# A change to a kernel

A Trainium2 kernel in raw Bass. Each change is traced through the code before it is run; then its result is given, and at the end why.

## The inputs

From the reference program:

~~~python
D_MODEL = 1024
BATCH = 1
SEQ = 256
DEPTH = 1
HEAD_DIM = 64
MOBA_HEADS = 8
MOBA_BLOCK = 256
MOBA_TOPK = 3
MOBA_Q_CHUNK = 16
SWA_Q_HEADS = 8
SWA_KV_HEADS = 2
SWA_WINDOW = 128
MEM_LEN = 256
XATTN_HEADS = 4
XATTN_HEAD_DIM = 128
N_GROUPS = 4
EXPERTS_PER_GROUP = 8
EXPERT_TOPK = 2
D_EXPERT = 256
RMS_EPS = 1e-6
NEG = -1e30
MOBA_WIDTH = MOBA_HEADS * HEAD_DIM
SWA_Q_WIDTH = SWA_Q_HEADS * HEAD_DIM
SWA_KV_WIDTH = SWA_KV_HEADS * HEAD_DIM
IN_SPLITS = (MOBA_WIDTH, MOBA_WIDTH, MOBA_WIDTH,
             SWA_Q_WIDTH, SWA_KV_WIDTH, SWA_KV_WIDTH,
             D_MODEL, D_MODEL)
IN_WIDTH = sum(IN_SPLITS)
kernel_name = "hybrid_moba_swa_gated_hiermoe"
_drawn_inputs = setup_inputs
def setup_inputs(seed: int = 0) -> dict:
    key = jax.random.key(seed)
    ks = jax.random.split(key, 24)
    L, D = DEPTH, D_MODEL
    f32 = jnp.float32
    nrm = lambda k, shape, fan_in: jax.random.normal(k, shape, f32) * (fan_in ** -0.5)
    gain = lambda k, shape: 1.0 + 0.02 * jax.random.normal(k, shape, f32)
    return {
        "x": jax.random.normal(ks[0], (BATCH, SEQ, D), f32),
        "mem": jax.random.normal(ks[1], (BATCH, MEM_LEN, D), f32),
        "mix_norm_g": gain(ks[2], (L, D)),
        "w_in": nrm(ks[3], (L, D, IN_WIDTH), D),
        "moba_out_w": nrm(ks[4], (L, MOBA_WIDTH, D), MOBA_WIDTH),
        "swa_out_w": nrm(ks[5], (L, SWA_Q_WIDTH, D), SWA_Q_WIDTH),
        "swa_sinks": 0.5 * jax.random.normal(ks[6], (L, SWA_Q_HEADS), f32),
        "mix_out_w": nrm(ks[7], (L, D, D), D),
        "xattn_norm_g": gain(ks[8], (L, D)),
        "mem_norm_g": gain(ks[9], (L, D)),
        "xattn_wq": nrm(ks[10], (L, D, XATTN_HEADS * XATTN_HEAD_DIM), D),
        "xattn_wkv": nrm(ks[11], (L, D, 2 * XATTN_HEADS * XATTN_HEAD_DIM), D),
        "xattn_wo": nrm(ks[12], (L, XATTN_HEADS * XATTN_HEAD_DIM, D), XATTN_HEADS * XATTN_HEAD_DIM),
        "ffn_norm_g": gain(ks[13], (L, D)),
        "router_group_w": nrm(ks[14], (L, D, N_GROUPS), D),
        "router_group_b": 0.01 * jax.random.normal(ks[15], (L, N_GROUPS), f32),
        "router_expert_w": nrm(ks[16], (L, D, N_GROUPS * EXPERTS_PER_GROUP), D),
        "router_expert_b": 0.01 * jax.random.normal(ks[17], (L, N_GROUPS * EXPERTS_PER_GROUP), f32),
        "expert_w_gate": nrm(ks[18], (L, N_GROUPS, EXPERTS_PER_GROUP, D, D_EXPERT), D),
        "expert_w_up": nrm(ks[19], (L, N_GROUPS, EXPERTS_PER_GROUP, D, D_EXPERT), D),
        "expert_w_down": nrm(ks[20], (L, N_GROUPS, EXPERTS_PER_GROUP, D_EXPERT, D), D_EXPERT),
        "final_norm_g": gain(ks[21], (D,)),
    }
def setup_inputs(seed=0):
    import zlib
    import numpy as np
    out = dict(_drawn_inputs(seed))
    spreads = {}
    factors = {'xattn_norm_g': 8.0,
     'mem_norm_g': 8.0,
     'router_group_b': 200.0,
     'router_expert_b': 42.488,
     'final_norm_g': 20.814,
     'ffn_norm_g': 8.0}
    for name, (base, spread) in spreads.items():
        noise = np.random.default_rng([zlib.crc32(name.encode()), seed]).standard_normal(out[name].shape)
        drawn = base * np.exp(spread * noise) if base else spread * noise
        out[name] = __import__('jax').numpy.asarray(drawn.astype(out[name].dtype))
    for name, factor in factors.items():
        out[name] = (out[name] * factor).astype(out[name].dtype)
    return out
~~~

## The kernel

This version passes the check below. Parts that the changes do not touch are left out, as marked.

~~~python
from contextlib import ExitStack
import concourse.bass as bass
from concourse import mybir
P = 128
class HalvesByK:
    def __init__(self, first, second, each):
        self.parts, self.each = (first, second), each
    def __getitem__(self, index):
        part, k = divmod(index[1], self.each)
        return self.parts[part][(index[0], k, *index[2:])]
def hybrid_layer(nc, x, mem, mix_norm_g, w_in, moba_out_w, swa_out_w, swa_sinks, mix_out_w, xattn_norm_g,
                 mem_norm_g, xattn_wq, xattn_wkv, xattn_wo, ffn_norm_g, router_group_w, router_group_b,
# ... lines 13 to 17 left out
    T, D = x.shape[1], x.shape[2]
    TT, KD = T // P, D // P
    HD, HEADS, WINDOW = 64, 8, 128
    PAIRS = HEADS // 2
    XH = 4
# ... lines 23 to 25 left out
    NG, EPG = expert_w_gate.shape[1], expert_w_gate.shape[2]
    NE, FE = NG * EPG, expert_w_gate.shape[4]
    KF = FE // P
    WIN = 32
    QE = P // WIN
# ... lines 31 to 34 left out
    CW = 256
    HK = 4
# ... lines 37 to 71 left out
    NC, NH = len(kinds), len(halves)
    at = {k: kinds.index(k) for k in kinds}
# ... lines 74 to 78 left out
    def evac_count(c):
        if kinds[c] in ON_DVE:
            return sum(ON_DVE.get(k, 0) for k in kinds[:c + 1])
        held = 1 if at["vx"] <= c < last["vx"] else 0
        return sum(k not in ON_DVE for k in kinds[:c + 1]) - held - (1 if c >= last["vx"] else 0)
    NW, NS = 3, 3
# ... lines 85 to 104 left out
    with ctx:
# ... lines 106 to 110 left out
        def sb(name, shape, dt, offset=None):
            n = 4
            for s in shape[1:]:
                n *= s
            offset = region((n + 31) // 32 * 32) if offset is None else offset
            return nc.alloc_sbuf_tensor_at(name, shape, dt, offset=offset)
# ... lines 117 to 141 left out
        g_first = sb("g_first", [KD, P], F32, sc_at + 512)
        xprob = sb("xprob", [P, XH, TT, T], F32, sc_at)
        w_at = region(NW * HK * CW * 4)
        w_raw = sb("w_raw", [P, NW, HK, CW], F32, w_at)
        spare_at = region(4096)
        ring_at = [region(8192) for _ in range(NS)]
        w_hi = [sb(f"w_hi{b}", [P, HK, CW], F32R, a) for b, a in enumerate(ring_at)]
        w_lo = [sb(f"w_lo{b}", [P, HK, CW], F32R, a + 4096) for b, a in enumerate(ring_at)]
# ... lines 150 to 152 left out
        h2T_hi = sb("h2T_hi", [P, KD, T], F32R, mix_at)
        h2T_lo = sb("h2T_lo", [P, KD, T], F32R, mix_at + 8192)
        oxT_hi = sb("oxT_hi", [P, XH, T], F32R, mix_at)
        oxT_lo = sb("oxT_lo", [P, XH, T], F32R, mix_at + 8192)
        xpT = sb("xpT", [P, 2, 2 * T], F32, mix_at + 4096)
        h3T = [sb(f"h3T{u}", [P, 2, T], F32, mix_at + (4096, 6144, 12288, 14336)[u]) for u in range(4)]
        xres_at = region(8192)
        xres = sb("xres", [P, TT, D], F32, xres_at)
        slot_at += [mem_at, r3, r3 + 8192, r1, r1 + 8192, r2, r2 + 8192, sc_at, w_at, w_at + 8192, *ring_at,
                    mix_at, mix_at + 8192, xres_at]
        assert len(slot_at) == SLOTS and spare_at == w_at + 12288
        assert all(slot_at[s + 1] == slot_at[s] + 8192 for s in range(SLOTS - 1))
        slot_pairs = [sb(f"moe_pair{s}", [P, 4096], F32, slot_at[2 * s]) for s in range(SLOTS // 2)]
        slots = [slot_pairs[s // 2][:, s % 2 * 2048:(s % 2 + 1) * 2048] for s in range(SLOTS)]
        xn_at = region(8192)
        xn = sb("xn", [P, TT, D], F32, xn_at)
# ... lines 169 to 174 stand in the diff
        y1_sb = sb("y1_sb", [P, 512], F32, own + 2048)
        hid = sb("hid", [P, FE], F32, own + 2048)
        hidT = sb("hidT", [P, KF, P], F32, own + 2048)
        selwT = sb("selwT", [P, T], F32, own + 4096)
        sel = sb("sel", [P, TT, QE, WIN], F32, own + 5120)
        dist = sb("dist", [P, 2, SK], F32, own)
        vx = sb("vx", [P, TT, XH * P], F32, own)
        ones = sb("ones", [P, P], F32, own + 3072)
        below = sb("below", [P, P], F32, own + 3584)
        ones_r = sb("ones_r", [P, P], F32R, own + 4096)
        below_r = sb("below_r", [P, P], F32R, own + 4608)
        wrg = sb("wrg", [P, KD, NG + NE], F32, own + 5120)
# ... lines 187 to 197 left out
                    n *= s
                at += (n + 31) // 32 * 32
                assert at <= end
                return nc.alloc_sbuf_tensor_at(name, shape, dt, offset=at - (n + 31) // 32 * 32)
            return tile
        small = packed(own, own + 2048)
        logit = small("logit", [P, TT, NE])
# ... lines 205 to 215 stand in the diff
        wfirst = small("wfirst", [P, TT, NE])
        cmax, over, nover = small("cmax", [P, 1]), small("over", [P, 8]), small("nover", [P, 1])
        wboth, posm = sb("wboth", [P, TT, NE], F32), sb("posm", [P, TT, NE], F32)
        trips = sb("trips", [P, 1], I32)
        ident = sb("ident", [P, P], F32)
        gains_moe = sb("gains_moe", [P, KH, RUN], F32)
        br_all = sb("br_all", [P, NG + NE], F32)
        iota_e = sb("iota_e", [P, NE], F32)
# ... lines 224 to 227 left out
        br = sb("br", [1, NG + NE], F32, mix_at)
# ... lines 229 to 231 left out
        gains = early("gains", [P, 4, KD])
# ... lines 233 to 239 left out
        PJ, SC, PT, PO = ([ctx.enter_context(nc.psum_tensor(f"{n}{i}", [P, 512], F32)) for i in range(2)]
                          for n in ("proj", "score", "probt", "attno"))
        LOGIT, LISTED, COUNTS = SC[0], SC[1], PT[0]
        ACC = ((PO[0], PJ[1]), (PO[1], PT[1]))
        HID_T, SEL_T = PT[0][:, 0:KF * P], SC[1][:, 0:T]
        LAST_UP = PT[0][:, FE:2 * FE]
        LAST_Y1 = (SC[1][:, 0:CW], PT[0][:, 0:CW])
# ... lines 247 to 253 stand in the diff
        mem_in, first_gain_in, gain_in, small_in, wr_in, fin_in, gm_in = (
            sem(n) for n in ("mem_in", "first_gain_in", "gain_in", "small_in", "wr_in", "fin_in", "gm_in"))
        w_first_in, hi_part, lo_part = (sem(n) for n in ("w_first_in", "hi_part", "lo_part"))
        w_in_sem = [sem(f"w_loaded{i}") for i in range(NW)]
        moe_in = [sem(f"moe_loaded{i}") for i in range(SLOTS)]
        ends_in = [sem(f"first_and_last_loaded{c}") for c in range(MOE_CHUNKS)]
        LAST_LANDED = 48
        last_cols_in = sem("last_columns_loaded")
        c_ident, c_ones, c_misc, c_gain, c_sink = (
            sem(n) for n in ("c_ident", "c_ones", "c_misc", "c_gain", "c_sink"))
        c_gain_ps = sem("c_gain_ps")
        hi_done, lo_done, half_done, ev_act, ev_dve = (
            sem(n) for n in ("hi_done", "lo_done", "half_done", "ev_act", "ev_dve"))
        sq_done, ms_done, rs_done, xn_done, row_ps, row_set = (
            sem(n) for n in ("sq_done", "ms_done", "rs_done", "xn_done", "row_ps", "row_set"))
        nt_ps, nt_hi, nt_lo = (sem(n) for n in ("nt_ps", "nt_hi", "nt_lo"))
        s_ps, s_bias, s_max, s_exp, s_inv, s_norm, pt_ps, pt_sb, pv_ps, mix_hi, mix_lo = (
            sem(n) for n in ("s_ps", "s_bias", "s_max", "s_exp", "s_inv", "s_norm", "pt_ps", "pt_sb", "pv_ps",
                             "mix_hi", "mix_lo"))
        sig_done, mg_part, mg_sum, mg_hi, mg_lo = (
            sem(n) for n in ("sig_done", "mg_part", "mg_sum", "mg_hi", "mg_lo"))
        xscale_set = sem("xscale_set")
        xs_ps, xs_max, xs_exp, xs_inv, xs_norm, xpt_ps, xpt_act, xpt_dve, xpv_ps, ox_hi, ox_lo = (
            sem(n) for n in ("xs_ps", "xs_max", "xs_exp", "xs_inv", "xs_norm", "xpt_ps", "xpt_act", "xpt_dve",
                             "xpv_ps", "ox_hi", "ox_lo"))
        fin_g_ps, fin_g_set, ones_row_set = (sem(n) for n in ("fin_g_ps", "fin_g_set", "ones_row_set"))
        h3_act, h3_dve, r_ew, r_weight, r_posm, r_slots, w_step, logits_ps = (
            sem(n) for n in ("h3_act", "h3_dve", "r_ew", "r_weight", "r_posm", "r_slots", "w_step", "logits_ps"))
        r_step, r_top, r_exp, r_mask, pos_ps, trips_set = (
            sem(n) for n in ("r_step", "r_top", "r_exp", "r_mask", "pos_ps", "trips_set"))
        sel_made, gather_ps, moe_x_sb, selT_ps, selT_sb, chunk_used, silu_done, hid_done = (
            sem(n) for n in ("sel_made", "gather_ps", "moe_x_sb", "selT_ps", "selT_sb", "chunk_used",
                             "silu_done", "hid_done"))
        hidT_ps, hidT_sb, y_act, y_dve, y0_ps = (
# ... lines 288 to 293 stand in the diff
        back_ps = [[sem(f"back_ps{t}{half}") for half in range(2)] for t in range(TT)]
        fin_xg, fin_act, fin_dve, out_done = (sem(n) for n in ("fin_xg", "fin_act", "fin_dve", "out_done"))
        block = ctx.enter_context(nc.Block())
        MEM_NORM, X2_NORM, X3_NORM, FINAL_NORM = 1, 2, 3, 4
        V1 = last["vx"]
        def sq_count(n, t):
            return 2 * n + t + 1 if n in (0, MEM_NORM) else 4 + 4 * (n - X2_NORM) + 3 + t
        STEPS = HEADS + 3
        FIRST_UNDER = 6
        XS_BANKS = (SC[0], SC[1], PO[0], PO[1])
# ... lines 304 to 309 left out
        def _(sp):
            def load_half(g):
                if g >= NW:
                    sp.wait_ge(lo_done, g - NW + 1)
# ... lines 314 to 317 left out
            def load_whole(i, quad):
# ... lines 319 to 324 left out
                sp.dma_start(slots[s][:].unsqueeze(1), src).then_inc(moe_in[s], 16)
            def load_gate_or_up(c, s, e0, arrived):
                kh, j, pair = c // QE, c // 2 % 2, c % 2
                dst = slots[s][:].rearrange("p (e n) -> p e n", e=2)
                for i in range(2):
                    e = e0 + 2 * pair + i
                    sp.dma_start(dst[:, i:i + 1], (wg_v, wu_v)[j][kh, :, e:e + 1, :]).then_inc(arrived, 16)
            def load_down_pair(c, s, e0, arrived):
                kt, pair = divmod(c - GU_CHUNKS, 2)
                dst = slots[s][:].rearrange("p (e d) -> p e d", e=2)
                for i in range(2):
                    e = e0 + 2 * pair + i
                    sp.dma_start(dst[:, i:i + 1], wd_v[kt, :, e:e + 1, :]).then_inc(arrived, 16)
# ... lines 338 to 345 left out
            def load_last(c):
# ... lines 347 to 349 left out
                else:
# ... lines 351 to 353 left out
                    for i in range(parts):
                        col = half * 512 + i * width
                        dst = slots[s][:, i * QE * width:(i + 1) * QE * width].rearrange("p (e d) -> p e d", e=QE)
                        sp.dma_start(dst, wd_v[kt, :, e0:e0 + QE, col:col + width])\
                            .then_inc(last_cols_in if i else ends_in[c], 16)
            for t in range(TT):
                sp.dma_start(xres[:, t], x[0, t * P:(t + 1) * P, :]).then_inc(x_in[t], 16)
# ... lines 361 to 367 left out
            for g in range(NW, NH):
# ... lines 369 to 387 left out
                if g in (2 * last["mix"] + 5, 2 * last["mix"] + 7):
                    sp.wait_ge(half_done, 2 * last["mix"] + 2)
                    load_first(11 + (g - 2 * last["mix"] - 5) // 2)
                if g == 2 * at["vx"] + 5:
                    sp.wait_ge(half_done, 2 * at["vx"] + 2)
                    load_first(13)
            assert prefetched == 8
            sp.wait_ge(half_done, 2 * V1 + 2)
# ... lines 396 to 398 left out
            sp.wait_ge(lo_done, NH - 1)
            load_first(16)
            sp.wait_ge(lo_done, NH)
            load_first(17)
            for b in range(NS):
                sp.wait_ge(half_done, NH - NS + b + 1)
                load_first(18 + b)
            sp.wait_ge(logits_ps, 1)
# ... lines 407 to 409 left out
            sp.wait_ge(res_copied, 1)
# ... lines 411 to 429 left out
        def _(pool):
            pool.memset(ident[:], 0.0).then_inc(c_misc, 1)
# ... lines 432 to 459 left out
            pool.tensor_copy(ones_r[:], ones[:]).then_inc(c_misc, 1)
            pool.tensor_copy(below_r[:], below[:]).then_inc(c_misc, 1)
            def inverse_root(n):
                for t in range(TT):
                    pool.wait_ge(ms_done, 2 * n + t + 1)
                    pool.tensor_tensor(rnorm[:, n, t:t + 1], mean_eps[:, n, t:t + 1], mhalf[:, 0:1], ALU.pow)\
                        .then_inc(rs_done, 1)
# ... lines 467 to 494 left out
            for t in range(TT):
# ... lines 496 to 500 left out
                pool.tensor_tensor(wboth[:, t], wboth[:, t], wfirst[:, t], ALU.add).then_inc(r_weight, 1)
            inverse_root(FINAL_NORM)
        @block.scalar
        def _(act):
            act.dma_start(g_first[:], mix_norm_g[0].rearrange("(k p) -> k p", p=P)).then_inc(first_gain_in, 16)
            for i, g in enumerate((mem_norm_g, xattn_norm_g, ffn_norm_g)):
                act.dma_start(g_rows[i * KD:(i + 1) * KD, :], g[0].rearrange("(k p) -> k p", p=P)).then_inc(gain_in, 16)
# ... lines 508 to 511 left out
            act.dma_start(br[:, 0:NG], router_group_b).then_inc(small_in, 16)
            act.dma_start(br[:, NG:NG + NE], router_expert_b).then_inc(small_in, 16)
# ... lines 514 to 524 left out
            def unit_hi(n, hi, u):
                act.wait_ge(nt_ps, 4 * n + u + 1)
# ... lines 527 to 531 left out
            def split_hi(g):
# ... lines 533 to 535 left out
                if g >= NS:
                    act.wait_ge(half_done, g - NS + 1)
                act.activation(w_hi[g % NS][:], w_raw[:, g % NW], ACT.Copy).then_inc(hi_done, 1)
            def evacuate(c):
                k, i, src = kinds[c], kinds[:c].count(kinds[c]), PJ[c % 2]
                two = src[:].rearrange("p (a n) -> p a n", a=2)
                act.wait_ge(half_done, 2 * c + 2)
# ... lines 543 to 547 left out
            def evacuate_values():
                act.wait_ge(half_done, 2 * last["va"] + 2)
                for t in range(TT):
                    act.wait_ge(rs_done, t + 1)
                    act.activation(va[:, t], VA_BANKS[t][:], ACT.Copy, scale=rnorm[:, 0, t:t + 1]).then_inc(ev_act, 1)
# ... lines 553 to 563 left out
            def prob_out(j):
# ... lines 565 to 567 left out
                for hh in range(2):
                    act.activation(probT[:, hh], PT[hh][:, 0:SK], ACT.Copy).then_inc(pt_sb, 1)
            def mix_out_hi(j):
                act.wait_ge(pv_ps, j + 1)
                act.activation(mixT_hi[:, j], PO[j % 2][:, 0:T], ACT.Copy).then_inc(mix_hi, 1)
# ... lines 573 to 577 left out
            act.activation(w_hi[0][:, 0:2], w_raw[:, 0, 0:2], ACT.Copy).then_inc(hi_part, 1)
            unit_hi(0, hT_hi, 1)
            act.wait_ge(w_in_sem[0], 16)
            act.activation(w_hi[0][:, 2:4], w_raw[:, 0, 2:4], ACT.Copy).then_inc(hi_done, 1)
            act.wait_ge(w_in_sem[1], 16)
            act.activation(w_hi[1][:, 0:2], w_raw[:, 1, 0:2], ACT.Copy).then_inc(hi_part, 1)
            unit_hi(0, hT_hi, 2)
            act.activation(w_hi[1][:, 2:4], w_raw[:, 1, 2:4], ACT.Copy).then_inc(hi_done, 1)
# ... lines 586 to 617 left out
            act.wait_ge(ev_dve, evac_count(last["gate"]))
            sigmoids(0)
            def merged_hi(m):
                act.wait_ge(mg_sum, m + 1)
                act.activation(mgT_hi[:, 2 * m:2 * m + 2], gates[:, 2 * m:2 * m + 2], ACT.Copy).then_inc(mg_hi, 1)
# ... lines 623 to 648 left out
            act.wait_ge(ev_dve, evac_count(last["mix"]))
# ... lines 650 to 666 left out
            act.wait_ge(half_done, 2 * V1 + 2)
            act.activation(vx[:, 0], VX_BANKS[0][:], ACT.Copy).then_inc(ev_act, 1)
            def ox_out_hi(h):
                act.wait_ge(xpv_ps, h + 1)
                act.activation(oxT_hi[:, h], PO[h % 2][:, 0:T], ACT.Copy).then_inc(ox_hi, 1)
            for h in range(XH):
                if h % 2 == 0:
# ... lines 674 to 676 left out
                    act.activation(xpT[:, 0], XT_BANKS[0][:], ACT.Copy).then_inc(xpt_act, 1)
# ... lines 678 to 681 left out
            split_hi(2 * V1 + 5)
            def h3_out(u):
                act.wait_ge(nt_ps, 4 * X3_NORM + u + 1)
                act.activation(h3T[u][:], NT_BANKS3[u][:].rearrange("p (k q) -> p k q", k=2),
                               ACT.Copy).then_inc(h3_act, 1)
            h3_out(0)
            act.wait_ge(ev_dve, evac_count(NC - 1) - 2)
# ... lines 689 to 700 stand in the diff
                    act.activation(dst, src, ACT.Copy, scale=rnorm[:, X3_NORM, t:t + 1]).then_inc(xg_done, 1)
            act.wait_ge(r_top, 2)
            for t in range(TT):
                act.activation(g_exp[:, t], g_log[:, t, 0:NG], ACT.Exp, bias=g_neg[:, t:t + 1],
                               accum_out=g_sum[:, t:t + 1]).then_inc(r_exp, 1)
            for t in range(TT):
                act.activation(e2[:, t:t + 1], e_top[:, t, 1:2], ACT.Exp, bias=e_neg[:, t:t + 1]).then_inc(r_exp, 1)
            def expert_quad(n, gate_chunks=GU_CHUNKS):
                act.wait_ge(chunk_used, n * MOE_CHUNKS + gate_chunks)
                act.activation(hid[:], PJ[0][:, 0:FE], ACT.Silu).then_inc(silu_done, 1)
                act.wait_ge(hidT_ps, n + 1)
                act.activation(hidT[:], HID_T.rearrange("p (k s) -> p k s", k=KF), ACT.Copy).then_inc(hidT_sb, 1)
                act.wait_ge(y0_ps, n + 1)
                act.activation(y0_sb[:], SC[0][:], ACT.Copy).then_inc(y_act, 1)
# ... lines 715 to 723 left out
            for half in range(2):
                for t in range(TT):
                    act.wait_ge(back_ps[t][half], more * 2 + 4)
                    squares(FINAL_NORM, ACC[t][half][:], t, half, fin_rows)
            for t in range(TT):
                act.wait_ge(fin_xg, t + 1)
                act.wait_ge(rs_done, 2 * FINAL_NORM + t + 1)
# ... lines 731 to 735 left out
        def _(dve):
            def means(n, t):
                dve.wait_ge(sq_done, sq_count(n, t))
                dve.tensor_scalar(mean_eps[:, n, t:t + 1], mean_sq[:, n, t, 0:1], mean_sq[:, n, t, 1:2], EPS,
                                  ALU.add, ALU.add).then_inc(ms_done, 1)
            def normalise(n, src, tiles=range(TT)):
                for t in range(TT):
                    means(n, t)
                for t in tiles:
                    dve.wait_ge(rs_done, 2 * n + t + 1)
# ... lines 746 to 754 left out
            def split_lo(g):
# ... lines 756 to 758 left out
                dve.tensor_tensor(w_lo[g % NS][:], w_raw[:, g % NW], w_hi[g % NS][:].bitcast(F32), ALU.subtract)\
                    .then_inc(lo_done, 1)
            def bias_and_max(j):
# ... lines 762 to 765 left out
                for hh in range(2):
                    h = 2 * (j % PAIRS) + hh
                    dve.scalar_tensor_tensor(out=scores[:, b, hh], in0=dist[:, int(swa)], scalar=2.0 ** -(h + 1),
                                             in1=SC[hh][:, 0:SK], op0=ALU.mult, op1=ALU.add).then_inc(s_bias, 1)
# ... lines 770 to 785 left out
            def inverse_sums(j):
                b = j % 2
                dve.wait_ge(s_exp, s_exp_count(j))
                if j >= PAIRS:
                    dve.tensor_tensor(rsum[:, b], rsum[:, b], sink_exp[:, b], ALU.add).then_inc(c_sink, 1)
# ... lines 791 to 797 left out
            def evacuate(c):
                k, i, src = kinds[c], kinds[:c].count(kinds[c]), PJ[c % 2]
                two = src[:].rearrange("p (a n) -> p a n", a=2)
                rows = rnorm_row[:].unsqueeze(1).broadcast_to([P, 2, T])
                dve.wait_ge(half_done, 2 * c + 2)
# ... lines 803 to 815 left out
                op.then_inc(ev_dve, 1)
            dve.wait_ge(c_gain_ps, 1)
            dve.tensor_copy(gains[:, 0], PO[0][:, 0:KD]).then_inc(c_gain, 1)
            def part_lo(g, part):
                cols = slice(2 * part, 2 * part + 2)
                dve.wait_ge((hi_part, hi_done)[part], g + 1)
                dve.tensor_tensor(w_lo[g][:, cols], w_raw[:, g, cols], w_hi[g][:, cols].bitcast(F32), ALU.subtract)\
                    .then_inc((lo_part, lo_done)[part], 1)
# ... lines 824 to 832 left out
            for c in range(FIRST_UNDER):
# ... lines 834 to 838 left out
                if c == 0:
                    dve.wait_ge(row_ps, 1)
                    dve.tensor_copy(rnorm_row[:], PO[1][:, T:2 * T]).then_inc(row_set, 1)
# ... lines 842 to 847 left out
                    dve.tensor_copy(br_all[:], consts[:, HEADS:HEADS + NG + NE]).then_inc(c_gain, 1)
# ... lines 849 to 877 left out
            for m in range(4):
# ... lines 879 to 881 left out
                dve.wait_ge(half_done, 2 * c + 1)
# ... lines 883 to 888 left out
                dve.wait_ge(half_done, 2 * c + 2)
                dve.tensor_tensor(gb, gb, PT[c % 2][:].rearrange("p (a n) -> p a n", a=2), ALU.mult)\
                    .then_inc(ev_dve, 1)
                dve.wait_ge(mg_part, m + 1)
                dve.wait_ge(ev_dve, evac_count(c))
                dve.tensor_tensor(ga, ga, gb, ALU.add).then_inc(mg_sum, 1)
            def add_residual(src, col):
                dst = xres[:, :, col:col + CW]
                dve.tensor_tensor(dst, dst, src[:].rearrange("p (t n) -> p t n", t=TT), ALU.add).then_inc(ev_dve, 1)
            def add_mixed(banks, col):
                for t in range(TT):
                    dst = xres[:, t, col:col + 512]
                    dve.tensor_tensor(dst, dst, banks[t][:], ALU.add).then_inc(ev_dve, 1)
# ... lines 902 to 907 left out
            for d in range(2):
# ... lines 909 to 913 left out
                dve.wait_ge(half_done, 2 * c + 4)
# ... lines 915 to 923 left out
            dve.wait_ge(rs_done, 2 * (X2_NORM + 1))
# ... lines 925 to 947 left out
            dve.wait_ge(half_done, 2 * V1 + 2)
            dve.tensor_copy(vx[:, 1], VX_BANKS[1][:]).then_inc(vx_set, 1)
            def ox_out_lo(h):
                dve.wait_ge(ox_hi, h + 1)
                dve.tensor_tensor(oxT_lo[:, h], PO[h % 2][:, 0:T], oxT_hi[:, h].bitcast(F32), ALU.subtract)\
# ... lines 953 to 955 left out
                    dve.wait_ge(xpt_ps, h + 1)
                    if h > 1:
                        dve.wait_ge(xpv_ps, h - 1)
                    dve.tensor_copy(xpT[:, 1], XT_BANKS[1][:]).then_inc(xpt_dve, 1)
                    ox_out_lo(h - 1)
                elif h:
                    ox_out_lo(h - 1)
# ... lines 963 to 981 stand in the diff
                steps[0] += 1
                for t in ts:
                    done[t] = steps[0]
            def after(ts):
                dve.wait_ge(r_step, max(done[t] for t in ts))
            both_tiles = range(TT)
            mark(both_tiles, dve.memset(g_log[:], BIG))
            after(both_tiles)
            dve.wait_ge(rs_done, 2 * (X3_NORM + 1))
            dve.wait_ge(logits_ps, 1)
            for t in range(TT):
                mark([t], dve.scalar_tensor_tensor(out=g_log[:, t, 0:NG], in0=LOGIT[:, t * 64:t * 64 + NG],
                                                   scalar=rnorm[:, X3_NORM, t:t + 1], in1=br_all[:, 0:NG],
                                                   op0=ALU.mult, op1=ALU.add))
            for t in range(TT):
                after([t])
                mark([t], dve.max(g_top[:, t], g_log[:, t]))
            for t in range(TT):
                dve.scalar_tensor_tensor(out=logit[:, t], in0=LOGIT[:, t * 64 + NG:t * 64 + NG + NE],
                                         scalar=rnorm[:, X3_NORM, t:t + 1], in1=br_all[:, NG:NG + NE],
                                         op0=ALU.mult, op1=ALU.add)
            for t in range(TT):
# ... lines 1004 to 1013 stand in the diff
                                                      scalar=BIG, in1=logit[:].rearrange("p t (g e) -> p t g e", g=NG),
                                                      op0=ALU.mult, op1=ALU.add))
            for t in range(TT):
                after([t])
                mark([t], dve.max(e_top[:, t], e_log[:, t].rearrange("p g e -> p (g e)")))
            for t in range(TT):
# ... lines 1020 to 1035 stand in the diff
                .then_inc(r_posm, 1)
            dve.wait_ge(r_posm, 1)
            iota_s = iota_place[:].unsqueeze(1).unsqueeze(1).broadcast_to([P, TT, QE, WIN])
            def one_hots(experts):
# ... lines 1040 to 1045 stand in the diff
            mark(both_tiles, dve.tensor_scalar(over[:, 0:ROUNDS - 1], iota_e[:, 1:ROUNDS], float(WIN), cmax[:],
                                               ALU.mult, ALU.is_lt))
            after(both_tiles)
            mark(both_tiles, dve.tensor_reduce(nover[:], over[:, 0:ROUNDS - 1], axis=AX.X, op=ALU.add))
            after(both_tiles)
            dve.tensor_scalar(trips[:], nover[:], float(ROUND_PAIRS), float(ROUND_PAIRS - 2), ALU.mult, ALU.add).then_inc(trips_set, 1)
            dve.wait_ge(r_exp, 2 * TT)
            mark(both_tiles, dve.scalar_tensor_tensor(out=den[:], in0=e2[:], scalar=1.0, in1=g_sum[:], op0=ALU.add,
                                                      op1=ALU.mult))
            after(both_tiles)
            mark(both_tiles, dve.reciprocal(ew[:, 0], den[:]))
            after(both_tiles)
# ... lines 1058 to 1060 left out
            def expert_quad(n, experts, next_experts=None, up=PJ[0][:, FE:2 * FE]):
                for u in range(4):
                    pair = slice(u % 2 * 2, u % 2 * 2 + 2)
                    dve.wait_ge(gather_ps, n * 4 + u + 1)
                    dve.tensor_tensor(moe_x[:, pair],
                                      SC[u % 2][:, 0:2 * P].rearrange("p (k s) -> p k s", k=2),
                                      gains_moe[:, u // 2, pair].unsqueeze(2)
                                      .broadcast_to([P, 2, P]), ALU.mult).then_inc(moe_x_sb, 1)
                dve.wait_ge(r_weight, TT)
                dve.tensor_tensor(sel[:], sel[:], wboth[:, :, experts].unsqueeze(3)
                                  .broadcast_to([P, TT, QE, WIN]), ALU.mult).then_inc(sel_made, 1)
                dve.tensor_scalar(posm[:, :, experts], posm[:, :, experts], -float(WIN), None, ALU.add)\
# ... lines 1073 to 1081 left out
                if next_experts is None:
                    for h in range(2):
                        dve.wait_ge(fin_g_ps, h + 1)
                        dve.tensor_copy(fin_g[:, h * 512:(h + 1) * 512], PJ[0][:]).then_inc(fin_g_set, 1)
                    for i in range(2):
                        dve.wait_ge(y1_ps, i + 1)
                        dve.tensor_copy(y1_last[:, i * CW:(i + 1) * CW], LAST_Y1[i]).then_inc(y1_sb_set, 1)
                    return
                dve.wait_ge(chunk_used, n * MOE_CHUNKS + MOE_CHUNKS)
                dve.tensor_copy(y1_sb[:], SC[1][:]).then_inc(y_dve, 1)
# ... lines 1092 to 1103 left out
            for t in range(TT):
                dve.wait_ge(sq_done, sq_count(X3_NORM, TT - 1) + t + 1)
# ... lines 1106 to 1109 left out
            for t in range(TT):
                dve.wait_ge(rs_done, 2 * FINAL_NORM + t + 1)
# ... lines 1112 to 1114 left out
        def _(pe):
# ... lines 1116 to 1121 left out
            def transpose_normalised(ready):
                for units in ((0, 1), (2, 3)):
                    for t in range(TT):
                        pe.wait_ge(*ready[t])
                        for u in units:
                            op = transpose_unit(NT_BANKS, xn, u, t)
                            if t == TT - 1:
                                op.then_inc(nt_ps, 1)
            def transpose_residual(banks, u, added_count):
                pe.wait_ge(ev_dve, added_count)
                for t in range(TT):
                    op = transpose_unit(banks, xres, u, t)
                op.then_inc(nt_ps, 1)
            def product(ps, a, b, start, stop):
                pe.matmul(ps, a[0], b[0], start=start, stop=False, skip_group_check=True)
                pe.matmul(ps, a[0], b[1], start=False, stop=False, skip_group_check=True)
                return pe.matmul(ps, a[1], b[0], start=False, stop=stop, skip_group_check=True)
            def half_chunk(g, hi, lo, ready=None, before=0, tiles=1):
                c, h = divmod(g, 2)
                kind, b = kinds[c], g % NS
                own = kind in ("merge", "xo")
                ps = PT[c % 2] if own and h else PJ[c % 2]
                if h == 0 and c >= 2:
                    e = bank_user_before(c)
                    pe.wait_ge(ev_dve if kinds[e] in ON_DVE else ev_act, evac_count(e))
                if g == 2 * at["merge"] + 1:
                    pe.wait_ge(nt_lo, 4 * MEM_NORM + 2)
                pe.wait_ge(lo_part if g < 2 else lo_done, g + 1)
                k0 = {"merge": h * HK, "xo": 0}.get(kind, h * HK)
                opens, closes = own or h == 0, own or h == 1
                for k in range(HK):
                    if ready is not None and k % tiles == 0:
                        pe.wait_ge(ready, before + (k0 + k) // tiles + 1)
                    if g < 2 and k == 2:
                        pe.wait_ge(lo_done, g + 1)
                    for j in range(2):
                        W = (w_hi[b][:, k], w_lo[b][:, k])
                        wcol = [w[:, j * P:(j + 1) * P] for w in W]
                        X = (hi[:, k0 + k], lo[:, k0 + k])
                        xcol = [v[:, j * P:(j + 1) * P] for v in X]
                        start, stop = opens and k == 0 and j == 0, closes and k == HK - 1
                        if kind in ("va", "vx", "mix", "xo"):
                            op = product(ps[:, j * T:(j + 1) * T], xcol, W, start, stop)
                        else:
                            op = product(ps[:, j * T:(j + 1) * T], wcol, X, start, stop)
                op.then_inc(half_done, 1)
            def wide_quarter(g, banks, hi, lo, ready=None):
                kind, b = kinds[g // 2], g % NS
                i = (g - 2 * at[kind]) % 4
                pe.wait_ge(lo_done, g + 1)
# ... lines 1172 to 1174 left out
                for k in range(2):
                    X = (hi[:, 2 * i + k], lo[:, 2 * i + k])
# ... lines 1177 to 1179 left out
                op.then_inc(half_done, 1)
            def pair_scores(j):
                swa, i = divmod(j, PAIRS)
                pe.wait_ge(ev_dve, evac_count(at["kvb"] if swa else at["ka"] + i // 2))
# ... lines 1184 to 1186 left out
                for tt in range(TT):
                    for hh in range(2):
                        rows = slice(hh * HD, (hh + 1) * HD)
# ... lines 1190 to 1204 left out
            def pair_values(j):
# ... lines 1206 to 1208 left out
                else:
                    pe.wait_ge(ev_act, evac_count(last["va"]))
# ... lines 1211 to 1230 left out
            pe.transpose(PO[0][:, 0:KD], g_first[:], ident[0:KD, 0:KD]).then_inc(c_gain_ps, 1)
            for t in range(TT):
                pe.wait_ge(x_in[t], 16)
                for u in range(4):
                    op = transpose_unit(NT_BANKS, xres, u, t)
                    if t == TT - 1:
                        op.then_inc(nt_ps, 1)
                warm(PJ[1], WARM[1 + t])
            for g in range(2 * FIRST_UNDER):
# ... lines 1240 to 1248 left out
                if g == 2:
# ... lines 1250 to 1258 left out
                    pe.wait_ge(rs_done, TT)
# ... lines 1260 to 1263 left out
            for i in range(STEPS):
# ... lines 1265 to 1270 left out
                if c == at["kvb"] + 1:
                    pe.wait_ge(ev_dve, evac_count(at["kvb"]))
# ... lines 1273 to 1303 left out
            def x_scores(h):
                pe.wait_ge(ev_act, evac_count((at["qx"], last["qx"])[h // 2]))
# ... lines 1306 to 1315 left out
            def x_transposes(h):
                pe.wait_ge(xs_norm, 2 * h + 2)
                for mt in range(2):
                    for tt in range(TT):
                        op = pe.transpose(XT_BANKS[h % 2][:, mt * T + tt * P:mt * T + (tt + 1) * P],
                                          xprob[:, h, tt, mt * P:(mt + 1) * P], ident[:])
                op.then_inc(xpt_ps, 1)
            def x_values(h):
# ... lines 1324 to 1326 left out
                for mt in range(2):
                    op = pe.matmul(PO[h % 2][:, 0:T], vx[:, mt, h * P:(h + 1) * P], xpT[:, h % 2, mt * T:(mt + 1) * T],
# ... lines 1329 to 1331 left out
            for h in range(XH):
                if h + 1 < XH:
                    x_transposes(h + 1)
                if h == 0:
                    pe.wait_ge(ev_act, evac_count(last["vx"]))
                    pe.wait_ge(vx_set, 1)
                x_values(h)
            X = 2 * at["xo"]
# ... lines 1340 to 1380 stand in the diff
                        op = pe.matmul(SC[k // 2 % 2][:, (k % 2) * P:(k % 2 + 1) * P], xg[:, t, k * P:(k + 1) * P],
                                       sel[:, t].rearrange("p e s -> p (e s)"), start=t == 0, stop=t == TT - 1)
                    if k % 2 == 1:
                        op.then_inc(gather_ps, 1)
            pe.wait_ge(xg_done, 2 * TT)
            pe.wait_ge(sel_made, 1)
            gather(0)
            def gate_up_first():
                for c in range(GU_CHUNKS):
# ... lines 1390 to 1395 left out
                    for r in range(FIRST_RUN):
                        k = FIRST_RUN * pair + r
                        for e in range(QE):
                            op = pe.matmul(PJ[0][e * WIN:(e + 1) * WIN, j * FE:(j + 1) * FE],
                                           moe_x[:, k % 4, e * WIN:(e + 1) * WIN], w[:, e, r], start=c == 0 and r == 0,
                                           stop=k == KD - 1, skip_group_check=True)
                    op.then_inc(chunk_used, 1)
            def gate_up_by_columns(q, n, arrived, up):
                for kh in range(KH):
                    if kh == 1:
                        gather(1)
                    for j in range(2):
# ... lines 1408 to 1411 left out
                        for r in range(RUN):
# ... lines 1413 to 1415 left out
                            for e in range(QE):
                                s = slot_of_chunk(q * MOE_CHUNKS + kh * QE + 2 * j + e // 2)
                                w = slots[s][:].rearrange("p (e r f) -> p e r f", e=2, r=RUN)
                                op = pe.matmul((PJ[0][:, 0:FE], up)[j][e * WIN:(e + 1) * WIN],
                                               moe_x[:, k % 4, e * WIN:(e + 1) * WIN], w[:, e % 2, r],
                                               start=k == 0 and (j == 0 or q == LAST_QUAD), stop=k == KD - 1,
                                               skip_group_check=True)
# ... lines 1423 to 1489 left out
            def back_to_tokens(t, half):
                pe.matmul(ACC[t][half][:], selwT[:, t * P:(t + 1) * P], (y0_sb, y1_sb)[half][:], start=False,
                          stop=True, skip_group_check=True).then_inc(back_ps[t][half], 1)
# ... lines 1493 to 1587 left out
~~~

## The check

Each version is built for the chip and then run in the instruction-level simulator with its race detector on. The run must end, and the outputs must be finite and agree with the reference within bounds. A version can fail by a data race, a semaphore race, a deadlock, NaN or inf, wrong values, a read of memory that it has not written, or a refusal by the build. The simulator fills memory that was never written with NaN and refuses most reads of bytes that still belong to an earlier tile. The race detector takes semaphore waits and drains, with what follows from them, as order. Queue order serves between TensorE's matmuls and transposes, except in the row-tile case below; on another engine it does not order a compute instruction's write after an earlier compute instruction's read, whatever the distance. It also counts as data races, when nothing orders them, two engines on one PSUM bank and 32-partition quadrant, reads included; two matmuls from different row tiles of one tiling mode into one bank and quadrant; and two Pool instructions in which different Q7 cores both read or both write the same 16 partitions, the cores being counted from each operand's start partition. A wait on an engine's compute instruction covers its earlier compute instructions. Most reads of SBUF or PSUM bytes last written under another tensor's name are refused, padding included.

## Change 1, to the kernel above

~~~diff
--- before.py
+++ after.py
@@ -169,6 +169,7 @@
         qx = sb("qx", [P, XH, T], F32, xn_at)
         kx = sb("kx", [P, XH, T], F32, xn_at + 4096)
         xg = sb("xg", [P, TT, D], F32, xn_at)
+        early_logits = sb("early_logits", [P, T], F32, xn_at + 4096)
         own = region(6272)
         moe_x = sb("moe_x", [P, 4, P], F32, own)
         y0_sb = sb("y0_sb", [P, 512], F32, own)
@@ -205,11 +206,10 @@
         g_log = small("g_log", [P, TT, 8])
         g_top, e_top = small("g_top", [P, TT, 8]), small("e_top", [P, TT, 8])
         g_idx, e_idx = small("g_idx", [P, TT, 8], U32), small("e_idx", [P, TT, 8], U32)
-        g_idf = small("g_idf", [P, TT, 8])
         g_exp, g_sum, g_neg = small("g_exp", [P, TT, 4]), small("g_sum", [P, TT]), small("g_neg", [P, TT])
         other, e_log = small("other", [P, TT, NG]), small("e_log", [P, TT, NG, EPG])
         e_neg, e2 = small("e_neg", [P, TT]), small("e2", [P, TT])
-        picked, both = small("picked", [P, TT, 2, NE]), small("both", [P, TT, NE], F32R)
+        picked, both = small("picked", [P, TT, 2, NE], F32R), small("both", [P, TT, NE], F32R)
         small = packed(own + 3072, own + 4096)
         den, ew = small("den", [P, TT]), small("ew", [P, 2, TT])
         e_idf = small("e_idf", [P, TT, 8])
@@ -247,7 +247,9 @@
         NT_BANKS = (PT[0], PT[1], SC[0], SC[1])
         VA_BANKS, VX_BANKS, XT_BANKS = PO, PT, PJ
         MIX_BANKS = (PO, SC)
-        NT_BANKS3 = (SC[0], SC[1], PT[1], PO[1])
+        NT_BANKS3 = (SC[0], SC[1], PT[1])
+        LAST_NT, LAST_XO = (PO[1], SC[1]), (PT[0], PJ[1])
+        EARLY = PJ[0]
         def sem(name):
             return ctx.enter_context(nc.semaphore(name))
         x_in = [sem(f"x_in{t}") for t in range(TT)]
@@ -288,6 +290,7 @@
             sem(n) for n in ("hidT_ps", "hidT_sb", "y_act", "y_dve", "y0_ps"))
         y1_ps, y1_sb_set = sem("y1_ps"), sem("y1_sb_set")
         vx_set = sem("vx_set")
+        xo_tile_ps, early_ps, early_set = sem("xo_tile_ps"), sem("early_logits_ps"), sem("early_logits_set")
         vbt_ps, vb_set = sem("vbt_ps"), sem("vb_set")
         slots_moved = sem("slots_moved")
         xg_done, res_copied = sem("xg_done"), sem("res_copied")
@@ -689,12 +692,16 @@
             for t in range(TT):
                 row_squares(X3_NORM, xres, t, 0)
             h3_out(2)
-            act.wait_ge(ev_dve, evac_count(NC - 1))
-            for t in range(TT):
+            for t in range(TT):
+                act.wait_ge(ev_dve, evac_count(NC - 1) + t)
                 row_squares(X3_NORM, xres, t, 1)
-            for t in range(TT):
-                act.wait_ge(rs_done, 2 * X3_NORM + t + 1)
-                for h in range(2):
+            act.wait_ge(early_ps, 1)
+            act.activation(early_logits[:], EARLY[:, 0:T], ACT.Copy).then_inc(early_set, 1)
+            for h in range(2):
+                for t in range(TT):
+                    act.wait_ge(rs_done, 2 * X3_NORM + t + 1)
+                    if t and not h:
+                        act.wait_ge(logits_ps, 1)
                     runs = slice(h * RUN, (h + 1) * RUN)
                     src = xres[:, t].rearrange("p (q r) -> p r q", r=KD)[:, runs]
                     dst = xg[:, t].rearrange("p (r q) -> p r q", r=KD)[:, runs]
@@ -963,19 +970,28 @@
             ox_out_lo(XH - 1)
             split_lo(2 * V1 + 4)
             split_lo(2 * V1 + 5)
-            def h3_out(u):
-                dve.wait_ge(nt_ps, 4 * X3_NORM + u + 1)
-                dve.tensor_copy(h3T[u][:], NT_BANKS3[u][:].rearrange("p (k q) -> p k q", k=2))\
-                    .then_inc(h3_dve, 1)
-            for m in range(4):
+            for m in range(3):
                 c, half = at["xo"] + m // 2, m % 2
                 dve.wait_ge(half_done, 2 * c + half + 1)
                 add_residual((PT if half else PJ)[c % 2], m * CW)
-                if m == 2:
-                    h3_out(1)
-            h3_out(3)
+            dve.wait_ge(nt_ps, 4 * X3_NORM + 2)
+            dve.tensor_copy(h3T[1][:], NT_BANKS3[1][:].rearrange("p (k q) -> p k q", k=2)).then_inc(h3_dve, 1)
+            def last_h3_out(t):
+                tokens = slice(t * P, (t + 1) * P)
+                dve.wait_ge(nt_ps, 4 * X3_NORM + 4 + t)
+                dve.tensor_copy(h3T[3][:, :, tokens], LAST_NT[t][:].rearrange("p (k q) -> p k q", k=2)[:, :, tokens])\
+                    .then_inc(h3_dve, 1)
+            for t in range(TT):
+                if t:
+                    dve.wait_ge(half_done, NH)
+                else:
+                    dve.wait_ge(xo_tile_ps, 1)
+                dst = xres[:, t, 3 * CW:]
+                dve.tensor_tensor(dst, dst, LAST_XO[t][:, 0:CW], ALU.add).then_inc(ev_dve, 1)
+            last_h3_out(0)
             for t in range(TT):
                 means(X3_NORM, t)
+            last_h3_out(1)
             steps, done = [0], [0] * TT
             def mark(ts, op):
                 op.then_inc(r_step, 1)
@@ -1004,10 +1020,8 @@
                 after([t])
                 mark([t], dve.max_index(g_idx[:, t], g_top[:, t], g_log[:, t]))
             after(both_tiles)
-            mark(both_tiles, dve.tensor_copy(g_idf[:], g_idx[:]))
-            after(both_tiles)
             mark(both_tiles, dve.tensor_tensor(other[:], iota_e[:, 0:NG].unsqueeze(1).broadcast_to([P, TT, NG]),
-                                               g_idf[:, :, 0:1].broadcast_to([P, TT, NG]), ALU.not_equal))
+                                               g_idx[:, :, 0:1].broadcast_to([P, TT, NG]), ALU.not_equal))
             after(both_tiles)
             mark(both_tiles, dve.scalar_tensor_tensor(out=e_log[:],
                                                       in0=other[:].unsqueeze(3).broadcast_to([P, TT, NG, EPG]),
@@ -1020,16 +1034,15 @@
                 after([t])
                 mark([t], dve.max_index(e_idx[:, t], e_top[:, t], e_log[:, t].rearrange("p g e -> p (g e)")))
             after(both_tiles)
-            mark(both_tiles, dve.tensor_copy(e_idf[:], e_idx[:]))
-            after(both_tiles)
-            mark(both_tiles, dve.tensor_tensor(
+            dve.tensor_tensor(
                 picked[:], iota_e[:].unsqueeze(1).unsqueeze(1).broadcast_to([P, TT, 2, NE]),
-                e_idf[:, :, 0:2].unsqueeze(3).broadcast_to([P, TT, 2, NE]), ALU.is_equal))
-            after(both_tiles)
-            dve.tensor_tensor(both[:], picked[:, :, 0], picked[:, :, 1], ALU.add).then_inc(r_mask, 1)
+                e_idx[:, :, 0:2].unsqueeze(3).broadcast_to([P, TT, 2, NE]), ALU.is_equal).then_inc(r_mask, 1)
+            dve.wait_ge(r_mask, 1)
+            dve.tensor_tensor(both[:], picked[:, :, 0].bitcast(F32), picked[:, :, 1].bitcast(F32), ALU.add)\
+                .then_inc(r_mask, 1)
             dve.tensor_scalar(g_neg[:], g_top[:, :, 0], -1.0, None, ALU.mult).then_inc(r_top, 1)
             dve.tensor_scalar(e_neg[:], e_top[:, :, 0], -1.0, None, ALU.mult).then_inc(r_top, 1)
-            dve.wait_ge(r_mask, 1)
+            dve.wait_ge(r_mask, 2)
             dve.wait_ge(pos_ps, 1)
             dve.scalar_tensor_tensor(out=posm[:], in0=LISTED[:, 0:TT * NE].rearrange("p (t e) -> p t e", t=TT),
                                      scalar=float(UNLISTED), in1=both[:].bitcast(F32), op0=ALU.add, op1=ALU.mult)\
@@ -1040,6 +1053,7 @@
                 dve.tensor_tensor(sel[:], posm[:, :, experts].unsqueeze(3).broadcast_to([P, TT, QE, WIN]),
                                   iota_s, ALU.is_equal).then_inc(sel_made, 1)
             one_hots(slice(0, QE))
+            dve.tensor_copy(e_idf[:], e_idx[:])
             dve.wait_ge(pos_ps, 2)
             mark(both_tiles, dve.tensor_reduce(cmax[:], COUNTS[:, 0:NE], axis=AX.X, op=ALU.max))
             after(both_tiles)
@@ -1340,41 +1354,74 @@
             half_chunk(X, oxT_hi, oxT_lo, ox_lo, 0, 1)
             half_chunk(X + 1, oxT_hi, oxT_lo)
             half_chunk(X + 2, oxT_hi, oxT_lo)
+            def last_xo_tile(t):
+                b = (X + 3) % NS
+                for k in range(HK):
+                    op = product(LAST_XO[t][:, 0:CW], [v[:, k, t * P:(t + 1) * P] for v in (oxT_hi, oxT_lo)],
+                                 (w_hi[b][:, k], w_lo[b][:, k]), k == 0, k == HK - 1)
+                return op
+            def last_transposes(t):
+                pe.wait_ge(ev_dve, evac_count(NC - 1) + t)
+                for i in range(2):
+                    k = KD - 2 + i
+                    op = pe.transpose(LAST_NT[t][:, i * T + t * P:i * T + (t + 1) * P], xres[:, t, k * P:(k + 1) * P],
+                                      ident[:])
+                op.then_inc(nt_ps, 1)
+            def early_pair(u):
+                for i in range(2):
+                    op = pe.matmul(EARLY[i * 64:i * 64 + NG + NE, 0:T], wrg[:, 2 * u + i], h3T[u][:, i], start=u == 0,
+                                   stop=u == 2, skip_group_check=True)
+                return op
+            def token_logits(t):
+                return LOGIT[:, t * 64:t * 64 + NG + NE]
+            def last_logits(t):
+                for i in range(2):
+                    op = pe.matmul(token_logits(t), h3T[3][:, i, t * P:(t + 1) * P], wrg[:, KD - 2 + i],
+                                   start=t == 0 and i == 0, stop=t == 1 and i == 1, skip_group_check=True)
+                return op
             transpose_residual(NT_BANKS3, 0, evac_count(NC - 1) - 3)
             transpose_residual(NT_BANKS3, 1, evac_count(NC - 1) - 2)
-            half_chunk(X + 3, oxT_hi, oxT_lo)
+            pe.wait_ge(lo_done, NH)
+            last_xo_tile(0).then_inc(xo_tile_ps, 1)
             transpose_residual(NT_BANKS3, 2, evac_count(NC - 1) - 1)
-            def logits(ks):
-                for k in ks:
-                    for t in range(TT):
-                        op = pe.matmul(LOGIT[:, t * 64:t * 64 + NG + NE], h3T[k // 2][:, k % 2, t * P:(t + 1) * P], wrg[:, k],
-                                       start=k == 0 and t == 0, stop=k == KD - 1, skip_group_check=True)
-                return op
+            last_xo_tile(1).then_inc(half_done, 1)
+            last_transposes(0)
             pe.wait_ge(h3_act, 1)
-            logits((0, 1))
-            transpose_residual(NT_BANKS3, 3, evac_count(NC - 1))
+            early_pair(0)
             pe.wait_ge(h3_dve, 1)
-            logits((2, 3))
+            early_pair(1)
             pe.wait_ge(h3_act, 2)
-            logits((4, 5))
+            early_pair(2).then_inc(early_ps, 1)
+            last_transposes(1)
             pe.wait_ge(h3_dve, 2)
-            logits((6, 7)).then_inc(logits_ps, 1)
-            def copy_residual(half):
-                for t in range(TT):
-                    op = pe.matmul(ACC[t][half][:], ident[:], xres[:, t, half * 512:(half + 1) * 512], start=True,
-                                   stop=True)
-                return op
+            last_logits(0)
+            pe.wait_ge(early_set, 1)
+            for t in range(TT):
+                for i in range(2):
+                    pe.matmul(token_logits(t), early_logits[:, t * P:(t + 1) * P], ident[:, i * 64:i * 64 + NG + NE],
+                              start=False, stop=t == 0 and i == 1, skip_group_check=True)
+            pe.wait_ge(h3_dve, 3)
+            last_logits(1).then_inc(logits_ps, 1)
+            def copy_residual(t, half):
+                return pe.matmul(ACC[t][half][:], ident[:], xres[:, t, half * 512:(half + 1) * 512], start=True,
+                                 stop=True)
             pe.wait_ge(sq_done, sq_count(X3_NORM, TT - 1))
-            copy_residual(0)
-            copy_residual(1).then_inc(res_copied, 1)
+            copy_residual(0, 0)
+            copy_residual(1, 0)
+            copy_residual(0, 1)
             pe.wait_ge(c_misc, 17)
             pe.wait_ge(r_mask, 1)
-            flat = both[:].rearrange("p t e -> p (t e)")
-            pe.matmul(LISTED[:, 0:2 * NE], below_r[:], flat, start=True, stop=False, skip_group_check=True)
-            pe.matmul(LISTED[:, NE:2 * NE], ones_r[:], both[:, 0], start=False, stop=True, skip_group_check=True)\
-                .then_inc(pos_ps, 1)
+            listed = LISTED[:, 0:2 * NE].rearrange("p (t e) -> p t e", t=TT)
+            for i in range(2):
+                pe.matmul(listed, below_r[:], picked[:, :, i], start=i == 0, stop=False, skip_group_check=True)
+            for i in range(2):
+                op = pe.matmul(LISTED[:, NE:2 * NE], ones_r[:], picked[:, 0, i], start=False, stop=i == 1,
+                               skip_group_check=True)
+            op.then_inc(pos_ps, 1)
+            pe.wait_ge(r_mask, 2)
             pe.matmul(COUNTS[:, 0:NE], ones_r[:], both[:, 0], start=True, stop=False)
             pe.matmul(COUNTS[:, 0:NE], ones_r[:], both[:, 1], start=False, stop=True).then_inc(pos_ps, 1)
+            copy_residual(1, 1).then_inc(res_copied, 1)
             def gather(half):
                 for k in range(half * 4, half * 4 + 4):
                     for t in range(TT):
~~~

### Trace

1. Hunks in order.
- `early_logits` [P, 256] F32 is placed at `xn_at + 4096`.
- `g_idf` goes away, and `picked` becomes F32R.
- `NT_BANKS3` shrinks to three banks. `LAST_NT`, `LAST_XO` and `EARLY = PJ[0]` appear.
- Semaphores `xo_tile_ps`, `early_ps` and `early_set` are added.
- ACT: per-tile waits for the second squares, a copy of EARLY, and `xg` written half-major with a `logits_ps` wait.
- DVE: the last residual add and the last h3T unit are split per token tile.
- The index-to-float copies are dropped or moved, and `r_mask` now counts 2.
- PE: the last xo half is per tile, logits for k 0..5 are transposed into EARLY, and LISTED comes from `picked`. `copy_residual(1, 1)` moves last.

2. Bank parity. Before, X+3 went to `PT[c % 2]` while unit 2 used PT[1]. `LAST_XO[0] = PT[0]` fits c = NC-1 even, giving m=0 PJ[1], m=1 PT[1], m=2 PJ[0], m=3 PT[0]. The definition of `kinds` is left out. Are the new targets free?
- PT[0] is the bank X+3 already used.
- PJ[1] was last read by the m=0 add, which unit 0's wait `evac_count(NC - 1) - 3` covers.
- PT[1] is covered by the wait at -2.
- PJ[0] is covered by unit 2's wait at -1, ahead of `early_pair(0)`.
These close among the visible users.

3. `last_xo_tile(t)`: out is [128, 256], stationary is oxT columns t*128.., moving is `w_hi[b][:, k]` [128, 256]. The old j loop computed the same products. Each tile has its own bank and sets start at k=0, so neither clears the other's bits. `ox_lo` was waited in X, and `lo_done` NH is waited here. `half_done` reaches NH on tile 1, so the SP waits for ring slots still cover tile 0, because matmuls complete in order.

4. Counts. `ev_dve` reaches E = evac_count(NC-1) with tile 0 and E+1 with tile 1; PE and ACT wait E + t. `nt_ps` from base 12 becomes 13, 14, 15, then 16 and 17 for the last transposes. DVE waits 14, 16 and 17; ACT waits 13 and 15. `h3_dve` is 1 (unit 1), 2 (tile 0) and 3 (tile 1). One engine increments each, in queue order, so no wait can be met by the wrong one.

5. Is there a cycle? PE goes unit 0, unit 1, tile 0, unit 2 (needs add m=2), tile 1, `last_transposes(0)` (needs the tile-0 add). DVE goes three adds, h3T[1] after 14, tile-0 add on `xo_tile_ps`, tile-1 add on `half_done` NH, then 16, means, 17. Means needs ACT's squares, and these precede ACT's `early_ps` wait. `early_pair(2)` needs `h3_out(2)`, which needs 15. `last_transposes(1)` then gives 17. PE's `early_set` wait depends on ACT after `early_ps`, and ACT's `logits_ps` wait needs `h3_dve` 3, which does not depend on `xg`. Every edge points backward, so no deadlock.

6. EARLY operands: stationary `wrg[:, k]` has 36 columns, output starts at partition 0 or 64. A width of 36 at partition 64 ends at 100, within a 64-column tile. Both are column tiles over the full 128 rows, with disjoint partitions, so the row-tile rule does not apply. The u=0 starts clear quadrants {0,1} and {2,3} separately; u=1,2 accumulate. Does ACT read unwritten rows 36..63 and 100..127? Those columns of PJ[0] still hold the finite X+2 product. The Trainium skill's PSUM page says that start clears bits but leaves data readable. They are later multiplied by identity zeros.

7. LOGIT assembly in SC[0]: `last_logits(0)` starts and clears the bank, writing columns 0..35. The early matmul for t=0 adds. For t=1, columns 64..99 have clear bits, so i=0 overwrites and i=1 adds; `last_logits(1)` adds. `ident[:, 0:36]` and `ident[:, 64:100]` select the even-k and odd-k sums. All eight k are included once. SC[0]'s unit 0 was read by ACT before `h3_act` 1.

8. Last transposes. SC[1] held unit 1, read by DVE, and PE waited `h3_dve` 1 before overwriting. PO[1] held attention output for h=3, covered by `ox_lo`. Columns i*256 + t*128 match the DVE slice `[:, :, tokens]`, so no unwritten column is read.

9. `early_logits` bytes are xg tile 1, bytes 0..1023. ACT writes the full tensor and PE reads it under that name. The `xg` write for h=0, t=1 covers the first 2048 bytes of tile 1 and waits `logits_ps` 1, which follows all PE reads and, through `early_set`, the earlier ACT write. The h=0, t=0 write is in tile 0. kx's readers finished scores long before. `xg_done` still totals 4.

10. `picked`: F32 iota against U32 e_idx, both converted on load, output 0/1 as F32R. DVE waits `r_mask` 1 before `both`, PE waits 1 for `picked` and 2 for `both`, and `posm` follows 2. LISTED gets below·(p0+p1) over both tiles and ones·(p0+p1) of tile 0 in columns 32..63, as before. The moving pattern [P, 2, 32] matches the output view. SC[1]'s last reader is covered by `h3_dve` 3.

11. `e_idf` is now copied after `one_hots`, with no increment of its own. The following `cmax` mark and its `after` cover it, including the WAR against later `moe_x` writes. Its bytes overlap `ones`, which Pool read before `c_misc` 17; DVE's `pos_ps` wait follows that. Does Pool read `e_idf` too early? The Pool lines that would read it are left out. The weights in that loop depend on `ew`, made later on DVE, so a wait on `r_ew` would cover the copy, but this is unseen.

12. `copy_residual`: PO[0] and PO[1] are guarded by `sq_done` and `h3_dve`, PJ[1] by `ev_dve` E+1, PT[1] by `h3_act` 2. `row_squares` has an output that is not printed; were it PJ[1], tile 1 would collide. Nothing printed shows that bank. `res_copied` stays after all four copies, and SP's wait on it keeps its meaning.

13. Nothing printed yields a fault. The riskiest access is `xg` over `early_logits`, closed by `if t and not h: act.wait_ge(logits_ps, 1)`. Remaining doubt lies in the omitted `row_squares` output and Pool's `e_idf` wait. The forecast is that it passes.

Verdict before the run: it passes the check (chance of passing: 77 in 100).

### Result

The version passed the check. It also gave the right result on a Trainium2 chip.

## Why change 1 passed

A near version failed with a data race:

~~~text
PsumBankConflict: PSUM bank conflict (core 0): PE WRITE(score0) and the earlier PE WRITE(score0) both use PSUM bank 2, partitions 0-31, and nothing orders them: the earlier instruction is PE instruction #1627 and engine PE is only synchronized with PE instructions through #1622. PSUM collision: two Tensor Engine matmuls from different row tiles (stationary operands at SBUF partitions 0 and 64, tiling mode 64x128) write the same PSUM bank quadrant (partitions 0-127 and 0-127) without ordering. The PE array runs different row tiles of one tiling mode concurrently; on trn2 this is NRT error 1004 (PSUM_COLLISION) at 4 or more fp32 columns per matmul and silently wrong sums at 1-2 columns.
[cut]
~~~

From that version to this one:

~~~diff
--- before.py
+++ after.py
@@ -697,5 +697,5 @@
                 row_squares(X3_NORM, xres, t, 1)
             act.wait_ge(early_ps, 1)
-            act.activation(early_logits[0:64 + NG + NE], EARLY[0:64 + NG + NE, 0:T], ACT.Copy).then_inc(early_set, 1)
+            act.activation(early_logits[:], EARLY[:, 0:T], ACT.Copy).then_inc(early_set, 1)
             for h in range(2):
                 for t in range(TT):
@@ -1399,7 +1399,6 @@
             for t in range(TT):
                 for i in range(2):
-                    rows = slice(i * 64, i * 64 + NG + NE)
-                    pe.matmul(token_logits(t), early_logits[rows, t * P:(t + 1) * P], ident[rows, rows], start=False,
-                              stop=t == 0 and i == 1, skip_group_check=True)
+                    pe.matmul(token_logits(t), early_logits[:, t * P:(t + 1) * P], ident[:, i * 64:i * 64 + NG + NE],
+                              start=False, stop=t == 0 and i == 1, skip_group_check=True)
             pe.wait_ge(h3_dve, 3)
             last_logits(1).then_inc(logits_ps, 1)
~~~

The easiest place to break is the sum of the early logits into `LOGIT = SC[0]`. `EARLY` holds even-k sums on partitions 0 to 35 and odd-k sums on 64 to 99, and both must be added into one 36-column range per token tile. The near version sliced the contraction: `early_logits[rows, t * P:(t + 1) * P]` with `ident[rows, rows]`. Its stationary operands thus had 36 rows starting at partitions 0 and 64, which the message calls mode 64x128. Those are different row tiles writing the same bank. The message reports two PE writes to score0, bank 2, the earlier #1627, with PE synchronized only through #1622. The pair is likely i = 0 and i = 1.

The rule is in the check, the message and the Trainium skill's PSUM page: TensorE queue order does not separate different row tiles of one tiling mode in one bank and quadrant.

This version contracts over all 128 partitions and selects by identity column: `early_logits[:, t * P:(t + 1) * P], ident[:, i * 64:i * 64 + NG + NE]`. There is then one row tile, and queue order serves. The full read needs every row written, which `act.activation(early_logits[:], EARLY[:, 0:T], ACT.Copy)` does. Rows 36 to 63 and 100 to 127 carry finite leftovers of the X + 2 product, multiplied by identity zeros.

The trace in hindsight. The forecast was right, but the decisive reason is only half there. Step 6 applied the row-tile rule to the `early_pair` matmuls and closed the leftover rows; step 7 checked the start flags and identity columns of the `LOGIT` sums but did not test their row tiles, where the near version failed. The riskiest access named in step 13, `xg` over `early_logits`, is soundly closed but is not that one.

Step 11's "the WAR against later `moe_x` writes" holds for `e_idx`, which the copy reads below `own + 2048`: `moe_x` is 4 * 128 * 4 = 2048 bytes from `own`, while `e_idf` lies above `own + 3072`. The later writer there is `y1_sb`, at `own + 2048` to `own + 4096`.

The doubts in steps 11 and 12, Pool's wait for `e_idf` and the output of `row_squares`, rested on left-out lines; the pass settles them for the check.

To carry over. When partial sums on different partition ranges are added by matmuls into one PSUM bank, check the start partition and row count of each stationary operand: slices at 0 and 64 in one tiling mode are different row tiles that queue order does not separate in one quadrant. If the full 128 rows are contracted instead, check that every row is written and finite.
